# A change to a kernel

A Trainium2 kernel in raw Bass. Each change is traced through the code before it is run; then its result is given, and at the end why.

## The inputs

From the reference program:

~~~python
D_MODEL = 1024
BATCH = 1
SEQ = 256
DEPTH = 2
HEAD_DIM = 64
ROPE_THETA = 10000.0
NORM_EPS = 1e-6
Q_BLOCK = 128
D_FF = 2816
A_HEADS = 4
IDX_HEADS = 4
IDX_DIM = 64
DSA_TOPK_MAX = 256
B_HEADS = 4
MOBA_BLOCK = 256
MOBA_TOPK = 3
C_HEADS = 8
C_GROUPS = 2
C_REP = C_HEADS // C_GROUPS
CMP_BLOCK = 32
CMP_STRIDE = 16
CMP_HIDDEN = 128
SLC_BLOCK = 64
SLC_TOPN = 16
WINDOW = 512
FORCE_SCORE = 1e30
N_BRANCH = 3
A_WIDTH = A_HEADS * HEAD_DIM
B_WIDTH = B_HEADS * HEAD_DIM
C_WIDTH = C_HEADS * HEAD_DIM
IN_SIZES = (A_WIDTH, 2 * HEAD_DIM, IDX_HEADS * IDX_DIM, IDX_DIM, IDX_HEADS, 3 * B_WIDTH, C_WIDTH, 6 * C_GROUPS * HEAD_DIM, 3 * C_HEADS, N_BRANCH * D_MODEL)
IN_COLS = sum(IN_SIZES)
kernel_name = 'hybrid_dsa_moba_nsa_macaron'
_drawn_inputs = setup_inputs
def setup_inputs(seed: int = 0) -> dict:
    key = jax.random.key(seed)
    k = jax.random.split(key, 22)
    L, D = DEPTH, D_MODEL
    def nrm(kk, shape, fan_in):
        return jax.random.normal(kk, shape, jnp.float32) * (fan_in ** -0.5)
    def gain(kk, shape):
        return 1.0 + 0.05 * jax.random.normal(kk, shape, jnp.float32)
    cmp_in = CMP_BLOCK * HEAD_DIM
    return {
        'x': jax.random.normal(k[0], (BATCH, SEQ, D), jnp.float32),
        'ffn1_norm': gain(k[1], (L, D)),
        'ffn1_w_gate': nrm(k[2], (L, D, D_FF), D),
        'ffn1_w_up': nrm(k[3], (L, D, D_FF), D),
        'ffn1_w_down': nrm(k[4], (L, D_FF, D), D_FF),
        'mix_norm': gain(k[5], (L, D)),
        'w_in': nrm(k[6], (L, D, IN_COLS), D),
        'cmp_pos_k': 0.1 * jax.random.normal(k[7], (L, CMP_BLOCK, HEAD_DIM), jnp.float32),
        'cmp_w1_k': nrm(k[8], (L, cmp_in, CMP_HIDDEN), cmp_in),
        'cmp_w2_k': nrm(k[9], (L, CMP_HIDDEN, HEAD_DIM), CMP_HIDDEN),
        'cmp_pos_v': 0.1 * jax.random.normal(k[10], (L, CMP_BLOCK, HEAD_DIM), jnp.float32),
        'cmp_w1_v': nrm(k[11], (L, cmp_in, CMP_HIDDEN), cmp_in),
        'cmp_w2_v': nrm(k[12], (L, CMP_HIDDEN, HEAD_DIM), CMP_HIDDEN),
        'w_branch_a': nrm(k[13], (L, A_WIDTH, D), A_WIDTH),
        'w_branch_b': nrm(k[14], (L, B_WIDTH, D), B_WIDTH),
        'w_branch_c': nrm(k[15], (L, C_WIDTH, D), C_WIDTH),
        'w_out': nrm(k[16], (L, D, D), D),
        'ffn2_norm': gain(k[17], (L, D)),
        'ffn2_w_gate': nrm(k[18], (L, D, D_FF), D),
        'ffn2_w_up': nrm(k[19], (L, D, D_FF), D),
        'ffn2_w_down': nrm(k[20], (L, D_FF, D), D_FF),
        'final_norm': gain(k[21], (D,)),
    }
def setup_inputs(seed=0):
    import zlib
    import numpy as np
    out = dict(_drawn_inputs(seed))
    spreads = {}
    factors = {'cmp_pos_k': 8.0}
    for name, (base, spread) in spreads.items():
        noise = np.random.default_rng([zlib.crc32(name.encode()), seed]).standard_normal(out[name].shape)
        drawn = base * np.exp(spread * noise) if base else spread * noise
        out[name] = jnp.asarray(drawn.astype(out[name].dtype))
    for name, factor in factors.items():
        out[name] = (out[name] * factor).astype(out[name].dtype)
    return out
~~~

## The kernel

This version passes the check below. Parts that the changes do not touch are left out, as marked.

~~~python
from contextlib import ExitStack
import numpy as np
import concourse.bass as bass
from concourse import mybir
F32 = mybir.dt.float32
F32R = mybir.dt.float32r
BF16 = mybir.dt.bfloat16
ALU = mybir.AluOpType
ACT = mybir.ActivationFunctionType
AX_X = mybir.AxisListType.X
ds = bass.ds
P = 128
SEQ, D, DFF, DEPTH = 256, 1024, 2816, 2
NT = SEQ // P
KD = D // P
HD = 64
EPS = 1e-6
ATT_SCALE = HD ** -0.5
IDX_SCALE = (4 * HD) ** -0.5
TOPK = SEQ // 4
NCMP, CMP_STRIDE, CMP_BLOCK = 15, 16, 32
CPAD = 16
BIG = 1e30
FILL = -3.0e38
TAKEN = -3.4e38
A_Q, A_K, A_V, I_Q, I_K, I_W = 0, 256, 320, 384, 640, 704
B_Q, B_K, B_V, C_Q = 708, 964, 1220, 1476
C_KC, C_VC, C_KS, C_VS, C_KW, C_VW, C_G, M_G = 1988, 2116, 2244, 2372, 2500, 2628, 2756, 2780
NPROJ = M_G
LASTU = NPROJ - 5 * 512
SLAB = 2048
FSTEP = 256
NSTEP = DFF // FSTEP
FFN_SLABS = 3 * NSTEP
MIX_SLABS = 33
LAYER_SLABS = 2 * FFN_SLABS + MIX_SLABS
M_CK, M_CV = 13, 14
S_CK, S_CV = FFN_SLABS + M_CK, FFN_SLABS + M_CV
LAYER_SPLITS = LAYER_SLABS - 2
M_BR, M_WO = 25, 29
QBLK = {"A": 0, "I": 2, "B": 4, "R": 6}
KBLK = {"A": 0, "I": 1, "B": 2, "S": 4, "W": 6}
NQB, NKB, NRB = 10, 8, 18
ROPE = {
# ... lines 45 to 51 left out
FILLS = [((0, 1), ("qs", 0), ("qs", 1)), ((2, 3), ("k", 0), ("q", 2)), ((4, 5), ("q", 3), ("k", 1)),
# ... lines 53 to 55 left out
NFILL = len(FILLS) + 2
T1 = 5
PAIRS = ["I", "C", "B", "S0", "S1", "W0", "W1", "A"]
NPOS = len(PAIRS) + 2
V_STEPS = 184
SETUP_WARM, SETUP_G = 1, 17
def build(nc, x_in, ffn1_w_gate, ffn1_w_up, ffn1_w_down, w_in, cmp_w1_k, cmp_w2_k, cmp_w1_v, cmp_w2_v,
# ... lines 63 to 65 left out
    with ctx:
        def sb(name, shape, dt=F32):
            return ctx.enter_context(nc.sbuf_tensor(name, shape, dt))
        def sem(name):
            return ctx.enter_context(nc.semaphore(name))
# ... lines 71 to 74 left out
        ht_hi = sb("ht_hi", [P, KD, SEQ], F32R)
        ht_lo = sb("ht_lo", [P, KD, SEQ], F32R)
# ... lines 77 to 83 left out
        gr = sb("gates", [P, NT * 3 * D])
# ... lines 85 to 128 left out
        ps = ctx.enter_context(nc.psum_tensor("ps", [P, 8, 512], F32))
# ... lines 130 to 167 left out
        gate_t = sem("gate_t")
# ... lines 169 to 174 left out
        ot_ps = sem("ot_ps")
        ot_h = sem("ot_h")
        y_ps = sem("y_ps")
# ... lines 178 to 180 left out
        def of(s):
            return s if isinstance(s, tuple) else (0, s)
        def slot(s):
            return of(s)[1] % 3
        def wait_raw(eng, l, s):
            i, c = of(s)
            eng.wait_ge(raw_in[c % 3], l * (32 * LAYER_SLABS // 3) + i * 32 + 32 * (c // 3 + 1))
        def wait_used(eng, l, s):
            i, c = of(s)
            eng.wait_ge(slab_used, l * LAYER_SLABS + i * 3 + (c + 1 + 3))
        def splits(c):
            return c - (c > S_CK) - (c > S_CV)
        def wait_hi(eng, l, s):
            i, c = of(s)
            eng.wait_ge(hi_done, l * LAYER_SPLITS + i * 3 + splits(c) + 1)
        def wait_lo(eng, l, s):
            i, c = of(s)
            eng.wait_ge(lo_done, l * LAYER_SPLITS + i * 3 + splits(c) + 1 + 3)
        def apart(eng):
            eng.sem_inc(waited, 1)
        def wait_step(eng, l, name):
            eng.wait_ge(v_step, l * V_STEPS + at_step[name])
        def score_views(t):
            if t == 0:
                return ps[:, 4, :].rearrange("p (h c) -> p h c", h=4)
            return ps[:, 2:4, :].rearrange("p b (h c) -> p (b h) c", h=2)
        def prob_view(b, t):
            a, w = (0, P) if t == 0 else (512, SEQ)
            return prob[:, b, a:a + 4 * w].rearrange("p (h c) -> p h c", h=4)
        def heads_of(pair):
            if pair == "A":
                return QBLK["A"], KBLK["A"], 0, lambda h: A_V, A_Q
            if pair == "I":
                return QBLK["I"], KBLK["I"], 0, None, None
            if pair == "B":
                return QBLK["B"], KBLK["B"], 1, lambda h: B_V + h * HD, B_Q
            g = int(pair[1])
            v = C_VS if pair[0] == "S" else C_VW
            return QBLK["R"] + 2 * g, KBLK[pair[0]] + g, 0, lambda h: v + g * HD, C_Q + g * 4 * HD
        PT_FILLS = [(0, 0), (1, 0), (1, 1)]
        def fills_before(e):
            return 0 if e <= 1 else 1 + 3 * (e - 2)
        PT_LAYER = fills_before(len(PAIRS))
        def act_parts(i):
            if isinstance(i, int) and i == NSTEP - 1:
                return [h[:, KD - 2:KD, :].rearrange("p j c -> p (j c)") for h in (ht_hi, ht_lo)]
            return [h[:, :, :].rearrange("p j c -> p (j c)") for h in (at_hi, at_lo)]
        PT_ACT = 1 + 2 * (len(PAIRS) - 2)
        def acts_before(e):
            return 0 if e <= 1 else 1 + 2 * (e - 2)
        def copy_fill(copy, f):
            bank = 4 + f % 4
            if f >= len(FILLS):
                v = f - len(FILLS)
                src = ps[:, bank, :].rearrange("p (g c) -> p g c", g=2)
                copy(kvs[0:64, v, :, :], src[0:64], 1.0)
                copy(kvs[64:P, v, :, 0:SEQ - 1], src[64:P, :, 1:SEQ], 1.0)
                return
            (k0, b0), (k1, b1) = FILLS[f][1:]
            if k0 == "n":
                copy(qn_t[:, b0:b0 + 2, :].rearrange("p b c -> p (b c)"), ps[:, bank, :], ATT_SCALE)
                return
            if k0 == k1 != "k":
                copy(q_t[:, b0:b0 + 2, :].rearrange("p b c -> p (b c)"), ps[:, bank, :], ATT_SCALE if k0 == "qs" else 1.0)
                return
            for j, (kind, b) in enumerate(FILLS[f][1:]):
                src = ps[:, bank, j * SEQ:(j + 1) * SEQ]
                if kind == "k":
                    copy(k_t[0:64, b, 0, :], src[0:64], 1.0)
# ... lines 250 to 252 left out
        def table_loads():
            for n, w in enumerate((cmp_w2_k, cmp_w2_k, cmp_w2_v)):
                yield w2_all[:, :, n, :], w.rearrange("l p d -> p l d")
            yield cos_s[:, :, :], cos_t.rearrange("(t p) c -> p t c", p=P)
            yield sin_s[:, :, :], sin_t.rearrange("(t p) c -> p t c", p=P)
        TABLE_DMAS = 5
        block = ctx.enter_context(nc.Block())
        @block.vector
        def _(dve):
            count = [0]
            def step(ins, name=None):
                count[0] += 1
                ins.then_inc(v_step, 1)
                if name is not None:
                    at_step[name] = count[0]
            def own(l):
                dve.wait_ge(v_step, l * V_STEPS + count[0])
            def convert(l, s, w=SLAB):
                wait_raw(dve, l, s)
                wait_hi(dve, l, s)
                i, c = of(s)
                wait_used(dve, l, (i, c - 3))
                n = slot(s)
                nc.vector.tensor_tensor(wlo[:, n, 0:w], raw[:, n, 0:w], whi[:, n, 0:w].bitcast(F32),
                                        ALU.subtract).then_inc(lo_done, 1)
            def prep(l, n, banks, blocks=range(4)):
                for k in [2 * b + j for b in blocks for j in range(2)]:
                    if k % 2 == 0:
                        dve.wait_ge(hth, (l * 3 + n) * KD + k + 2)
                    src = ps[:, banks[(k // 2) % 2], (k % 2) * SEQ:(k % 2 + 1) * SEQ]
                    nc.vector.scalar_tensor_tensor(ht_lo[:, k, :], src, gains[:, n * KD + k:n * KD + k + 1],
                                                   ht_hi[:, k, :].bitcast(F32), ALU.mult,
                                                   ALU.subtract).then_inc(htl, 1)
            def residual(l, n, bank0, factor, last_slab, banks=None):
                for g in range(4):
                    if g == 2 and banks:
# ... lines 289 to 300 left out
            def products(l, f, i):
                r = l * 2 + f
                for t in range(NT):
                    dve.wait_ge(silu_done, r * (2 * NSTEP) + i * 2 + t + 1)
                    if not (isinstance(i, int) and i == 0):
                        dve.wait_ge(at_ps, r * NSTEP + i)
                    bank = t + (6 if isinstance(i, int) and i == 0 else 0)
                    nc.vector.scalar_tensor_tensor(act[:, t, :], ps[:, bank, FSTEP:2 * FSTEP], rstd[:, t:t + 1],
                                                   sg[:, t, :], ALU.mult, ALU.mult).then_inc(act_done, 1)
            def act_rest(l, f, i):
                dve.wait_ge(ath, (l * 2 + f) * NSTEP + i + 1)
                hi, lo = act_parts(i)
                nc.vector.tensor_tensor(lo, ps[:, 2, :], hi.bitcast(F32), ALU.subtract).then_inc(atl, 1)
            def ffn(l, f):
                n, s0 = 2 * f, f * (FFN_SLABS + MIX_SLABS)
# ... lines 316 to 326 left out
                def one(i):
                    r, c = (0, 3 * i) if isinstance(i, int) else (i, 0)
                    convert(l, (r, s0 + c + 1))
                    convert(l, (r, s0 + c + 2))
                    products(l, f, i)
                    convert(l, (r, s0 + c + 3))
                    act_rest(l, f, i)
# ... lines 334 to 362 left out
            def fill_out(l, f):
                dve.wait_ge(fill_ps, l * NFILL + f + 1)
                copy_fill(lambda o, i, k: step(nc.vector.tensor_scalar(o, i, k, None, ALU.mult)), f)
                at_step["fill", f] = count[0]
            def cmp_windows(l):
                dve.wait_ge(fill_a, l * 7 + 7)
                dve.wait_ge(mix_ready, l * 2 + 2)
                own(l)
                for v in range(2):
                    for g in range(2):
                        for a in range(2):
                            win = kvs[:, v, g, 16 * a:16 * a + CMP_STRIDE * NCMP]\
                                .rearrange("p (n j r) -> p j n r", j=8, r=2)[:, :, :, 0]
                            o = cmpm[:, v, 8 * a:8 * a + 8, g * CPAD:g * CPAD + NCMP]
                            pb = pos_c[:, v, 8 * a:8 * a + 8].unsqueeze(2).broadcast_to([P, 8, NCMP])
                            step(nc.vector.tensor_tensor(o, win, pb, ALU.add), ("windows",))
# ... lines 379 to 396 left out
            def compressed_out(l):
                dve.wait_ge(cmp_ps, l * 2 + 2)
                src = ps[:, 7, 64:96].rearrange("p (g c) -> p g c", g=2)
                step(nc.vector.tensor_copy(kc_t[0:64, :, 0, :], src[0:64]))
                step(nc.vector.tensor_copy(kc_t[64:P, :, 1, :], src[64:P]), ("kc",))
                vb = ps[:, 7, 96:160].unsqueeze(1).broadcast_to([P, 8, HD])
                step(nc.vector.tensor_tensor(v_blk[:, :, :], vb, hsel[:, :].unsqueeze(2).broadcast_to([P, 8, HD]),
                                             ALU.mult), ("v_blk",))
            def maxima(l, e):
                pair, b = PAIRS[e], e % 2
                own(l)
                for t in range(NT):
                    dve.wait_ge(sc_ps, l * 16 + 2 * e + t + 1)
                    if pair == "C":
                        continue
                    step(nc.vector.tensor_reduce(nmax[:, b, 4 * t:4 * t + 4], score_views(t), AX_X, ALU.max,
                                                 negate=True), ("max", e))
                if pair == "C":
                    sc = ps[:, 4, 0:256].rearrange("p (h c) -> p h c", h=16)
                    step(nc.vector.tensor_reduce(nmax[:, b, :], sc, AX_X, ALU.max, negate=True))
                    own(l)
                    o = prob[:, b, 0:256].rearrange("p (h c) -> p h c", h=16)
                    step(nc.vector.tensor_tensor(o, sc, nmax[:, b, :].unsqueeze(2).broadcast_to([P, 16, CPAD]),
                                                 ALU.add), ("max", e))
# ... lines 421 to 460 left out
            def index_scores(l):
                dve.wait_ge(exp_done, l * len(PAIRS) + 1)
                for t in range(NT):
                    wv = work[:, 0:P] if t == 0 else work[:, P:3 * P]
                    for h in range(4):
                        own(l)
                        step(nc.vector.scalar_tensor_tensor(
                            wv, prob_view(0, t)[:, h, :], pr[:, t, I_W + h:I_W + h + 1],
                            cmask[:, t, 0:(t + 1) * P] if h == 0 else wv, ALU.mult, ALU.add), ("index",))
# ... lines 470 to 479 left out
                    own(l)
                    step(nc.vector.tensor_scalar(sel_b[:, :], work[:, :], TAKEN, -BIG, ALU.not_equal, ALU.mult),
                         ("selected",))
            def branch_out(l, br, order, pieces=range(4)):
                for g in pieces:
                    half, t = g // 2, g % 2
                    if g < 3:
                        dve.wait_ge(y_ps, l * 9 + order * 3 + g + 1)
                    else:
                        wait_used(dve, l, FFN_SLABS + (M_BR, M_BR + 2, M_BR + 3)[order])
                    dve.wait_ge(gate_ready, l * 12 + 4 * br + 2 * half + t + 1)
                    gv = gate[:, t, br, half * 512:(half + 1) * 512]
                    bank = g + (4 if order == 1 else 0)
                    step(nc.vector.tensor_tensor(gv, ps[:, bank, :], gv, ALU.mult), ("gated", br, g))
                    if order == 2:
                        own(l)
                        dve.wait_ge(zsum, l * 4 + g + 1)
                        step(nc.vector.tensor_tensor(gv, gv, gate[:, t, 1, half * 512:(half + 1) * 512],
                                                     ALU.add), ("z", g))
            def turned_rest(l, n):
                k, bank = 2 * (n % 4), 4 + n % 4
                dve.wait_ge(ot_h, l * 8 + n + 1)
                step(nc.vector.tensor_tensor(ht_lo[:, k:k + 2, :].rearrange("p k c -> p (k c)"), ps[:, bank, :],
                                             ht_hi[:, k:k + 2, :].rearrange("p k c -> p (k c)").bitcast(F32),
                                             ALU.subtract), ("turned", n))
            def mixer(l):
                S = FFN_SLABS
# ... lines 507 to 521 left out
                convert(l, S + 15)
                compress(l)
                convert(l, S + 16)
                rounds = [0, 1, 3, 2, 3, 3, 4, 0, 0, 0]
                done = 0
                for e in range(NPOS):
                    if 1 <= e - 2:
                        normed(l, e - 2)
                    if 2 <= e - 1 < len(PAIRS):
                        dve.wait_ge(pt_ps, l * PT_LAYER + fills_before(e - 1) + 2)
                        dve.wait_ge(o_ps, l * 7 + e - 2)
                        step(nc.vector.tensor_copy(p_t[:, 1, :], ps[:, 6, :]), ("pt", e - 1))
                    if e == 1:
                        compressed_out(l)
                    if 0 < e < len(PAIRS):
                        maxima(l, e)
                    if e == 1:
                        index_scores(l)
                    convert(l, S + 17 + e)
                    for _ in range(rounds[e]):
                        select_round(l, done)
                        done += 1
                assert done == 16
                for n in range(4):
                    turned_rest(l, n)
                convert(l, S + 27)
                branch_out(l, 1, 0)
                convert(l, S + 28)
                convert(l, S + 29)
                branch_out(l, 2, 1)
                branch_out(l, 0, 2, range(0, 3))
                turned_rest(l, 4)
                branch_out(l, 0, 2, range(3, 4))
                turned_rest(l, 5)
                convert(l, S + 30)
                for n in range(6, 8):
                    turned_rest(l, n)
                for m in range(31, 34):
                    convert(l, S + m)
                residual(l, 1, 0, 1.0, S + 32, (4, 5))
            dve.sem_inc(lo_done, 3)
            nc.vector.memset(k_t[:, :, :, :], 0.0).then_inc(setup_v, 1)
            dve.wait_ge(setup_pe, 1)
            nc.vector.tensor_copy(cols[:, :], ps[:, 0, 0:112]).then_inc(setup_v, 1)
            dve.wait_ge(setup_g, SETUP_G)
            convert(0, 0)
# ... lines 568 to 579 left out
        def _(pool):
            n = [0]
            def step(ins):
                n[0] += 1
                ins.then_inc(setup_g, 1)
            def own():
                pool.wait_ge(setup_g, n[0])
# ... lines 587 to 618 left out
            def layer_gains(l):
                nc.gpsimd.tensor_copy(gains.rearrange("p (n k) -> p n k", n=3),
                                      cols[:, 0:48].rearrange("p (n c) -> p n c", n=3)[:, :, ds(l * KD, KD)])\
                    .then_inc(cur_ready, 1)
            def mixer_constants(l):
                pool.wait_ge(tables_in, TABLE_DMAS * 16)
                nc.gpsimd.tensor_copy(pos_c, cols[:, 48:112].rearrange("p (v c) -> p v c", v=2)[:, :, ds(l * 16, 16)])\
                    .then_inc(mix_ready, 1)
                nc.gpsimd.tensor_copy(cur[:, 3 * KD + 32:].unsqueeze(1),
                                      w2_all[:, ds(l, 1), :, :].rearrange("p a b c -> p a (b c)"))\
                    .then_inc(mix_ready, 1)
            def norm(p):
                pool.wait_ge(ssq_done, p * NT + NT)
                apart(pool)
                nc.gpsimd.tensor_scalar(msq[:, :], ssq[:, :], 1.0 / D, EPS, ALU.mult, ALU.add).then_inc(rstd_ready, 1)
                pool.wait_ge(rstd_ready, p * 3 + 1)
                nc.gpsimd.tensor_tensor(rstd[:, :], msq[:, :], mhalf[:, :], ALU.pow).then_inc(rstd_ready, 1)
                pool.wait_ge(rstd_ready, p * 3 + 2)
                apart(pool)
                nc.gpsimd.tensor_scalar(hrstd[:, :], rstd[:, :], 0.5, None, ALU.mult).then_inc(rstd_ready, 1)
            with pool.Fori(0, DEPTH) as l:
                pool.wait_ge(htl, l * 3 * KD)
                layer_gains(l)
                norm(l * 3)
                mixer_constants(l)
                norm(l * 3 + 1)
                for w in range(6):
                    for t in range(NT):
                        pool.wait_ge(gate_t, l * 12 + 2 * w + t + 1)
                        apart(pool)
                        gv = gate[:, t, w // 2, (w % 2) * 512:(w % 2 + 1) * 512]
                        nc.gpsimd.tensor_scalar(gv, gv, 0.5, 0.5, ALU.mult, ALU.add).then_inc(gate_ready, 1)
                for g in range(4):
                    half, t = g // 2, g % 2
                    wait_step(pool, l, ("gated", 2, g))
                    a, b = (gate[:, t, br, half * 512:(half + 1) * 512] for br in (1, 2))
                    nc.gpsimd.tensor_tensor(a, a, b, ALU.add).then_inc(zsum, 1)
# ... lines 656 to 658 left out
            apart(pool)
            nc.gpsimd.tensor_scalar(msq[:, :], last_ms[:, 0:2], EPS, None, ALU.add).then_inc(rstd_ready, 1)
            for t in range(NT):
                pool.wait_ge(ssq_done, p * NT + 3 + t)
# ... lines 663 to 669 left out
        def _(eng):
# ... lines 671 to 675 left out
            def convert(l, s, w=SLAB):
                wait_raw(eng, l, s)
                i, c = of(s)
                wait_used(eng, l, (i, c - 3))
                n = slot(s)
                nc.scalar.activation(whi[:, n, 0:w], raw[:, n, 0:w], ACT.Copy).then_inc(hi_done, 1)
            def squares(p):
                for t in range(NT):
                    nc.scalar.activation(p_t[:, t, :].bitcast(BF16), x[:, t, :], ACT.Square,
                                         accum_out=ssq[:, t:t + 1]).then_inc(ssq_done, 1)
            def prep(l, n, banks, blocks=range(4)):
                for k in [2 * b + j for b in blocks for j in range(2)]:
                    eng.wait_ge(xt_ps, (l * 3 + n) * 4 + k // 2 + 1)
                    src = ps[:, banks[(k // 2) % 2], (k % 2) * SEQ:(k % 2 + 1) * SEQ]
                    nc.scalar.activation(ht_hi[:, k, :], src, ACT.Copy,
                                         scale=gains[:, n * KD + k:n * KD + k + 1]).then_inc(hth, 1)
                if 3 in blocks:
                    squares(l * 3 + n)
            def silu(l, f, i, first):
                r, s0 = l * 2 + f, f * (FFN_SLABS + MIX_SLABS)
                wait_used(eng, l, s0 + 1 if first else s0 + 3 * i if isinstance(i, int) else (i, s0))
                for t in range(NT):
                    if not first:
                        eng.wait_ge(act_done, r * (2 * NSTEP) + i * 2 + t - 1)
                    nc.scalar.activation(sg[:, t, :], ps[:, t + (6 if first else 0), 0:FSTEP], ACT.Silu,
                                         scale=rstd[:, t:t + 1]).then_inc(silu_done, 1)
            def act_round(l, f, i):
                eng.wait_ge(at_ps, (l * 2 + f) * NSTEP + i + 1)
                nc.scalar.activation(act_parts(i)[0], ps[:, 2, :], ACT.Copy).then_inc(ath, 1)
# ... lines 705 to 721 left out
                def one(i):
                    r, c = (0, 3 * i) if isinstance(i, int) else (i, 0)
                    convert(l, (r, s0 + c + 1))
                    convert(l, (r, s0 + c + 2))
                    silu(l, f, i, False)
                    convert(l, (r, s0 + c + 3))
                    act_round(l, f, i)
# ... lines 729 to 733 left out
            def project_out(l, u):
                w = 512 if u < 5 else LASTU
                wait_used(eng, l, FFN_SLABS + (2 * u + 1 if u < 5 else 10))
                for t in range(NT):
                    nc.scalar.activation(pr[:, t, u * 512:u * 512 + w], ps[:, 2 * (u % 2) + t, 0:w], ACT.Copy,
                                         scale=rstd[:, t:t + 1]).then_inc(proj_done, 1)
            def gates(l, w):
                wait_used(eng, l, FFN_SLABS + (12 if w == 0 else 16 + 2 * (w - 1)))
                for t in range(NT):
                    nc.scalar.activation(gate[:, t, w // 2, (w % 2) * 512:(w % 2 + 1) * 512], ps[:, t, :], ACT.Tanh,
                                         scale=hrstd[:, t:t + 1]).then_inc(gate_t, 1)
            def exps(l, e):
                pair, b = PAIRS[e], e % 2
                if pair == "I":
                    for t in range(NT):
                        eng.wait_ge(sc_ps, l * 16 + 2 * e + t + 1)
                        ins = nc.scalar.activation(prob_view(b, t), score_views(t), ACT.Relu, scale=IDX_SCALE)
                    ins.then_inc(exp_done, 1)
                    return
                wait_step(eng, l, ("max", e))
                if pair == "C":
                    pv = prob[:, b, 0:256]
                    nc.scalar.activation(pv, pv, ACT.Exp).then_inc(exp_done, 1)
                    return
                if e == 2:
                    wait_step(eng, l, ("index",))
                for t in range(NT):
                    for h in range(4):
                        ins = nc.scalar.activation(prob_view(b, t)[:, h, :], score_views(t)[:, h, :], ACT.Exp,
                                                   bias=nmax[:, b, 4 * t + h:4 * t + h + 1],
                                                   accum_out=den[:, b, 4 * t + h:4 * t + h + 1])
                ins.then_inc(exp_done, 1)
            def prob_out(l, e, f):
                eng.wait_ge(pt_ps, l * PT_LAYER + fills_before(e) + f + 1)
                if e > 1:
                    eng.wait_ge(o_ps, l * 7 + e - 1)
                w = 256 if PAIRS[e] == "C" else 512
                nc.scalar.activation(p_t[:, f, 0:w], ps[:, 5, 0:w], ACT.Copy).then_inc(pt_a, 1)
            def turned(l, n):
                k, bank = 2 * (n % 4), 4 + n % 4
                eng.wait_ge(ot_ps, l * 8 + n + 1)
                nc.scalar.activation(ht_hi[:, k:k + 2, :].rearrange("p k c -> p (k c)"), ps[:, bank, :],
                                     ACT.Copy).then_inc(ot_h, 1)
            def mixer(l):
                S = FFN_SLABS
# ... lines 779 to 788 left out
                for f in range(0, NFILL, 2):
                    eng.wait_ge(fill_ps, l * NFILL + f + 1)
                    copy_fill(lambda o, i, k: copied.append(nc.scalar.activation(o, i, ACT.Copy, scale=k)), f)
                    copied.pop().then_inc(fill_a, 1)
                    copied.clear()
                gates(l, 0)
                convert(l, S + 15)
                wait_step(eng, l, ("gelu arg",))
                nc.scalar.activation(hid3[:, :], hid2[:, :], ACT.Tanh, scale=0.7978845608028654).then_inc(gelu_t, 1)
                convert(l, S + 16)
                for e in range(NPOS):
                    if e in (2, 4, 6, 8):
                        gates(l, e // 2)
                    if 1 <= e - 1 < len(PAIRS):
                        prob_out(l, e - 1, 0)
                    convert(l, S + 17 + e)
                    if 2 <= e - 1 < len(PAIRS):
                        prob_out(l, e - 1, 2)
                    if e < len(PAIRS):
                        exps(l, e)
                gates(l, 5)
                for n in range(4):
                    turned(l, n)
                for m in range(27, 30):
                    convert(l, S + m)
                for n in range(4, 6):
                    turned(l, n)
                convert(l, S + 30)
                for n in range(6, 8):
                    turned(l, n)
                for m in range(31, 35):
                    convert(l, S + m)
            def warm_up():
                nc.scalar.activation(warm[:, :], mhalf[:, 0:1], ACT.Copy).then_inc(warmed, 1)
            copied = []
            eng.wait_ge(setup_g, SETUP_WARM)
# ... lines 825 to 839 left out
        def _(pe):
            def three(o, xh, xl, wh, wl, start, stop):
                nc.tensor.matmul(o, xh, wh, start=start, stop=False)
                nc.tensor.matmul(o, xh, wl, start=False, stop=False)
                return nc.tensor.matmul(o, xl, wh, start=False, stop=stop)
            def ready(l, s):
                wait_hi(pe, l, s)
                wait_lo(pe, l, s)
            def prep(l, n, banks, blocks=range(4)):
                for b in blocks:
                    pe.wait_ge(x_new, (l * 3 + n) * 4 + 2 * (b // 2) + 2)
                    if b >= 2:
                        pe.wait_ge(htl, (l * 3 + n) * KD + 2 * (b - 1))
                    for j in range(2):
                        for t in range(NT):
                            ins = nc.tensor.transpose(ps[:, banks[b % 2], j * SEQ + t * P:j * SEQ + (t + 1) * P],
                                                      x[:, t, (2 * b + j) * P:(2 * b + j + 1) * P], ident[:, :])
                    ins.then_inc(xt_ps, 1)
            def wide(l, s, k0, nk, banks, width, kstart, kstop, first=False, n=0, halfway=None):
                ready(l, s)
                wv = whi[:, slot(s), 0:nk * width].rearrange("p (k c) -> p k c", k=nk)
                wr = wlo[:, slot(s), 0:nk * width].rearrange("p (k c) -> p k c", k=nk)
                for kk in range(nk):
                    k = k0 + kk
                    if halfway and kk == nk // 2:
                        halfway()
                    if first:
                        pe.wait_ge(htl, (l * 3 + n) * KD + k + 1)
                    for t in range(NT):
                        ins = three(ps[:, banks[t], 0:width], ht_hi[:, k, t * P:(t + 1) * P],
                                    ht_lo[:, k, t * P:(t + 1) * P], wv[:, kk, :], wr[:, kk, :],
                                    k == kstart, k == kstop)
                ins.then_inc(slab_used, 1)
            def tall(l, s, hi, lo, k0, bank0, start, stop, signal=None, between={}):
                ready(l, s)
                wv = whi[:, slot(s), :].rearrange("p (j c) -> p j c", j=2)
                wr = wlo[:, slot(s), :].rearrange("p (j c) -> p j c", j=2)
                for g in range(4):
                    half, t = g // 2, g % 2
                    if g in between:
                        between[g]()
                    for j in range(2):
                        ins = three(ps[:, bank0 + g, :], hi[:, k0 + j, t * P:(t + 1) * P],
                                    lo[:, k0 + j, t * P:(t + 1) * P], wv[:, j, half * 512:(half + 1) * 512],
                                    wr[:, j, half * 512:(half + 1) * 512], start and j == 0, stop and j == 1)
                    if g == 3:
                        ins.then_inc(slab_used, 1)
                    elif signal is not None:
                        ins.then_inc(signal, 1)
            def gate_up(l, f, i, first=False, halfway=None):
                r, s0 = l * 2 + f, f * (FFN_SLABS + MIX_SLABS)
                if not first:
                    pe.wait_ge(act_done, r * (2 * NSTEP) + i * 2)
                for a in range(2):
                    s = s0 + a if first else s0 + 3 * i - 1 + a if isinstance(i, int) else (i, s0 - 1 + a)
                    wide(l, s, 4 * a, 4, (6, 7) if first else (0, 1), 512, 0, KD - 1, first, 2 * f,
                         halfway if a == 0 else None)
            def turn(l, f, i):
                r = l * 2 + f
                pe.wait_ge(act_done, r * (2 * NSTEP) + i * 2 + 2)
                for j in range(2):
                    for t in range(NT):
                        ins = nc.tensor.transpose(ps[:, 2, j * SEQ + t * P:j * SEQ + (t + 1) * P],
                                                  act[:, t, j * P:(j + 1) * P], ident[:, :])
                ins.then_inc(at_ps, 1)
            def down(l, f, i, s, start=False, between={}):
                pe.wait_ge(atl, (l * 2 + f) * NSTEP + i + 1)
                if isinstance(i, int) and i == NSTEP - 1:
                    tall(l, s, ht_hi, ht_lo, KD - 2, 4, False, True, sub_out, between)
                else:
                    tall(l, s, at_hi, at_lo, 0, 4, start, False, None, between)
# ... lines 911 to 953 left out
            def compress(l, v):
                s = FFN_SLABS + M_CK + v
                wait_raw(pe, l, s)
                w1 = raw[:, slot(s), :].rearrange("p (j c) -> p j c", j=16)
                for j in range(16):
                    ins = nc.tensor.matmul(ps[:, 7, 32 * v:32 * v + 32], w1[:, j, :], cmpm[:, v, j, :],
                                           start=j == 0, stop=j == 15)
                ins.then_inc(slab_used, 1)
            def scores(l, e):
                pair = PAIRS[e]
                if e:
                    pe.wait_ge(exp_done, l * len(PAIRS) + e)
                qb, kb, kstep, _, _ = heads_of(pair) if pair != "C" else (0,) * 5
                if pair == "A":
# ... lines 968 to 1000 left out
            def turn_probs(l, e, f):
                pair, b = PAIRS[e], e % 2
                if f == 0:
                    pe.wait_ge(exp_done, l * len(PAIRS) + e + 1)
                if pair == "C":
                    for t in range(NT):
                        ins = nc.tensor.transpose(ps[:, 5, t * P:(t + 1) * P], prob[:, b, t * P:(t + 1) * P],
                                                  ident[:, :])
                    ins.then_inc(pt_ps, 1)
                    return
                if f == 1 and PAIRS[e - 1] == "C":
                    wait_step(pe, l, ("norm", e - 1))
                if f == 2:
                    pe.wait_ge(pt_a, l * PT_ACT + acts_before(e) + 1)
                t, kt = PT_FILLS[f]
                for h in range(4):
                    ins = nc.tensor.transpose(ps[:, 6 if f == 1 else 5, h * P:(h + 1) * P],
                                              prob_view(b, t)[:, h, kt * P:(kt + 1) * P], ident[:, :])
                ins.then_inc(pt_ps, 1)
            def weighted(l, e):
                pair = PAIRS[e]
                pe.wait_ge(pt_a, l * PT_ACT + acts_before(e + 1))
                if e > 1:
                    wait_step(pe, l, ("pt", e))
                    wait_step(pe, l, ("norm", e - 1))
                if pair == "C":
                    for t in range(NT):
                        ins = nc.tensor.matmul(ps[:, 7 - t, :], p_t[:, 0, t * P:(t + 1) * P],
                                               v_blk[:, :, :].rearrange("p h c -> p (h c)"), start=True, stop=True)
                    ins.then_inc(o_ps, 1)
                    return
                vcol = heads_of(pair)[3]
                for t in range(NT):
                    for h in range(4):
                        for f, (ft, kt) in enumerate(PT_FILLS):
                            if ft != t:
                                continue
                            ins = nc.tensor.matmul(ps[:, 7, (t * 4 + h) * HD:(t * 4 + h + 1) * HD],
                                                   p_t[:, f, h * P:(h + 1) * P],
                                                   pr[:, kt, vcol(h):vcol(h) + HD], start=kt == 0, stop=kt == t,
                                                   skip_group_check=True)
                ins.then_inc(o_ps, 1)
            def turn_out(l, n):
                for j in range(2):
                    for t in range(NT):
                        k = 2 * (n % 4) + j
                        if n < 4:
                            c0 = (B_Q + k * P) if k < 2 else (C_Q + (k - 2) * P) if k < 6 else (A_Q + (k - 6) * P)
                            src = pr[:, t, c0:c0 + P]
                        else:
                            src = gate[:, t, 0, k * P:(k + 1) * P]
                        ins = nc.tensor.transpose(ps[:, 4 + n % 4, j * SEQ + t * P:j * SEQ + (t + 1) * P], src,
                                                  ident[:, :])
                ins.then_inc(ot_ps, 1)
            def mixer(l):
                S = FFN_SLABS
                for u in range(5):
# ... lines 1058 to 1060 left out
                    for a in range(2):
                        wide(l, S + 2 * u + a, 4 * a, 4, banks, 512, 0, KD - 1, u == 0, 1,
                             (lambda: prep(l, 1, (2, 3), [2, 3])) if u == a == 0 else None)
                pe.wait_ge(proj_done, l * 12 + 8)
                wide(l, S + 10, 0, KD, (2, 3), LASTU, 0, KD - 1)
                wait_step(pe, l, ("rope", 3))
                for f in range(T1):
                    if f == 0:
                        pe.wait_ge(proj_done, l * 12 + 10)
                    fill(l, f)
                wide(l, S + 11, 0, 4, (0, 1), 512, 0, KD - 1)
                pe.wait_ge(proj_done, l * 12 + 12)
                wait_step(pe, l, ("rope", 5))
                for f in range(T1, NFILL):
                    fill(l, f)
                wide(l, S + 12, 4, 4, (0, 1), 512, 0, KD - 1)
                wait_step(pe, l, ("windows",))
                compress(l, 0)
                compress(l, 1)
                def compressed():
                    wait_step(pe, l, ("hidden",))
                    nc.tensor.matmul(ps[:, 7, 64:96], w2k, hid[:, 0:32], start=True, stop=True).then_inc(cmp_ps, 1)
                    nc.tensor.matmul(ps[:, 7, 96:160], hid_v[:, :, :].rearrange("p h c -> p (h c)"), w2v, start=True,
                                     stop=True).then_inc(cmp_ps, 1)
                wait_step(pe, l, ("fill", 9))
                pe.wait_ge(fill_a, l * 7 + 7)
                for e in range(NPOS):
                    if e == 1:
                        wait_step(pe, l, ("v_blk",))
                    if 1 <= e - 1 < len(PAIRS):
                        turn_probs(l, e - 1, 0)
                        if e - 1 > 2:
                            turn_probs(l, e - 1, 1)
                    if e < len(PAIRS):
                        scores(l, e)
                    if e - 1 == 2:
                        turn_probs(l, e - 1, 1)
                    if 2 <= e - 1 < len(PAIRS):
                        turn_probs(l, e - 1, 2)
                    if e % 2 == 0:
                        pe.wait_ge(gate_t, l * 12 + e + 2)
                    wide(l, S + 15 + e, 4 * (e % 2), 4, (0, 1), 512, 0, KD - 1)
                    if e == 0:
                        compressed()
                    if 1 <= e - 1 < len(PAIRS):
                        weighted(l, e - 1)
                wait_step(pe, l, ("norm", len(PAIRS) - 1))
                for n in range(4):
                    turn_out(l, n)
                pe.wait_ge(gate_t, l * 12 + 12)
                wait_step(pe, l, ("turned", 0))
                tall(l, S + 25, ht_hi, ht_lo, 0, 0, True, True, y_ps)
                wait_step(pe, l, ("turned", 3))
                tall(l, S + 26, ht_hi, ht_lo, 2, 4, True, False)
                tall(l, S + 27, ht_hi, ht_lo, 4, 4, False, True, y_ps)
                wait_step(pe, l, ("gated", 1, 3))
                def turn_z(n):
                    wait_step(pe, l, ("z", 1 if n < 6 else 3))
                    turn_out(l, n)
                tall(l, S + 28, ht_hi, ht_lo, 6, 0, True, True, y_ps, {3: lambda: turn_z(4)})
                turn_z(5)
                wait_step(pe, l, ("gated", 0, 3))
                for a in range(4):
                    if a == 1:
                        turn_z(6)
                        turn_z(7)
                    wait_step(pe, l, ("turned", 4 + a))
                    if a < 3:
                        tall(l, S + 29 + a, ht_hi, ht_lo, 2 * a, 0, a == 0, False)
                    else:
                        tall(l, S + 32, ht_hi, ht_lo, 6, 0, False, True, sub_out,
                             {3: lambda: prep(l, 2, (4, 5), [0])})
                prep(l, 2, (4, 5), [1])
            pe.sem_inc(slab_used, 3)
            pe.wait_ge(rows_in, 16)
            pe.wait_ge(setup_g, 5)
            nc.tensor.transpose(ps[:, 0, 0:112], rows[:, :], ident[0:112, 0:112]).then_inc(setup_pe, 1)
            with pe.Fori(0, DEPTH) as l:
                ffn(l, 0)
                mixer(l)
                ffn(l, 1)
        @block.sync
        def _(sp):
            def load(l, s, parts):
                i, c = of(s)
                before = c - 3
                if before in (S_CK, S_CV):
                    wait_used(sp, l, before)
                else:
                    b = splits(before) if before >= 0 else before
                    sp.wait_ge(lo_done, l * LAYER_SPLITS + i * 3 + b + 1 + 3)
                for dst, src in parts:
                    sp.dma_start(dst, src).then_inc(raw_in[slot(s)], 16)
            def rows_cols(w, l, r0, nk, c0, n):
                v = w[ds(l, 1), ds(r0, nk * P), ds(c0, n)]
                return v.rearrange("a (k p) c -> p (a k) c", p=P)
            def slab(s, nk):
                return lambda w: raw[:, slot(s), 0:nk * w].rearrange("p (k c) -> p k c", k=nk)
            def load_gate_up(l, s, wg, wu, a, col):
                v = slab(s, 4)(512)
                load(l, s, [(v[:, :, 0:FSTEP], rows_cols(wg, l, 512 * a, 4, col, FSTEP)),
                            (v[:, :, FSTEP:], rows_cols(wu, l, 512 * a, 4, col, FSTEP))])
            def load_halves(l, s, w, r0, nk, c0, n):
                v = slab(s, nk)(n)
                h = nk // 2
                load(l, s, [(v[:, 0:h, :], rows_cols(w, l, r0, h, c0, n)),
                            (v[:, h:nk, :], rows_cols(w, l, r0 + h * P, h, c0, n))])
            def ffn(l, f, wg, wu, wd):
                s0 = f * (FFN_SLABS + MIX_SLABS)
                for a in range(2):
                    load_gate_up(l, s0 + a, wg, wu, a, 0)
                with sp.Fori(1, NSTEP) as i:
                    for a in range(2):
                        load_gate_up(l, (i, s0 - 1 + a), wg, wu, a, i * FSTEP)
                    load_halves(l, (i, s0 + 1), wd, i * FSTEP - FSTEP, 2, 0, D)
                load_halves(l, s0 + FFN_SLABS - 1, wd, DFF - FSTEP, 2, 0, D)
            def mixer(l):
                S = FFN_SLABS
# ... lines 1179 to 1206 left out
_INS = ["x", "ffn1_w_gate", "ffn1_w_up", "ffn1_w_down", "w_in", "cmp_w1_k", "cmp_w2_k", "cmp_w1_v", "cmp_w2_v",
        "w_branch_a", "w_branch_b", "w_branch_c", "w_out", "ffn2_w_gate", "ffn2_w_up", "ffn2_w_down", "final_norm"]
_ROWS = ["ffn1_norm", "mix_norm", "ffn2_norm", "cmp_pos_k", "cmp_pos_v"]
def rope_tables():
    half = HD // 2
    inv = np.float32(10000.0) ** (-np.arange(half, dtype=np.float32) / np.float32(half))
    ang = np.arange(SEQ, dtype=np.float32)[:, None] * inv[None, :].astype(np.float32)
    c, s = np.cos(ang).astype(np.float32), np.sin(ang).astype(np.float32)
    return np.concatenate([c, c], 1), np.concatenate([-s, s], 1)
def kernel(**inputs):
# ... lines 1217 to 1223 left out
    for name, a in given:
        arrays[f"in_{name}_dram"] = a
        args.append(nc.dram_tensor(f"in_{name}_dram", a.shape, mybir.dt.from_np(a.dtype), kind="ExternalInput").ap())
    args.append(nc.dram_tensor("out_0_dram", (1, SEQ, D), F32, kind="ExternalOutput").ap())
# ... lines 1228 to 1231 left out
~~~

## The check

Each version is built for the chip and then run in the instruction-level simulator with its race detector on. The run must end, and the outputs must be finite and agree with the reference within bounds. A version can fail by a data race, a semaphore race, a deadlock, NaN or inf, wrong values, a read of memory that it has not written, or a refusal by the build. The simulator fills memory that was never written with NaN and refuses most reads of bytes that still belong to an earlier tile. The race detector takes semaphore waits and drains, with what follows from them, as order. Queue order serves between TensorE's matmuls and transposes, except in the row-tile case below; on another engine it does not order a compute instruction's write after an earlier compute instruction's read, whatever the distance. It also counts as data races, when nothing orders them, two engines on one PSUM bank and 32-partition quadrant, reads included; two matmuls from different row tiles of one tiling mode into one bank and quadrant; and two Pool instructions in which different Q7 cores both read or both write the same 16 partitions, the cores being counted from each operand's start partition. A wait on an engine's compute instruction covers its earlier compute instructions. Most reads of SBUF or PSUM bytes last written under another tensor's name are refused, padding included.

## Change 1, to the kernel above

~~~diff
--- before.py
+++ after.py
@@ -221,6 +221,8 @@
         def fills_before(e):
             return 0 if e <= 1 else 1 + 3 * (e - 2)
         PT_LAYER = fills_before(len(PAIRS))
+        def y_bank(g):
+            return (g + 2) % 4
         def act_parts(i):
             if isinstance(i, int) and i == NSTEP - 1:
                 return [h[:, KD - 2:KD, :].rearrange("p j c -> p (j c)") for h in (ht_hi, ht_lo)]
@@ -489,7 +491,7 @@
                         wait_used(dve, l, FFN_SLABS + (M_BR, M_BR + 2, M_BR + 3)[order])
                     dve.wait_ge(gate_ready, l * 12 + 4 * br + 2 * half + t + 1)
                     gv = gate[:, t, br, half * 512:(half + 1) * 512]
-                    bank = g + (4 if order == 1 else 0)
+                    bank = (y_bank(g), 4 + g, g)[order]
                     step(nc.vector.tensor_tensor(gv, ps[:, bank, :], gv, ALU.mult), ("gated", br, g))
                     if order == 2:
                         own(l)
@@ -531,7 +533,7 @@
                         dve.wait_ge(pt_ps, l * PT_LAYER + fills_before(e - 1) + 2)
                         dve.wait_ge(o_ps, l * 7 + e - 2)
                         step(nc.vector.tensor_copy(p_t[:, 1, :], ps[:, 6, :]), ("pt", e - 1))
-                    if e == 1:
+                    if e == 0:
                         compressed_out(l)
                     if 0 < e < len(PAIRS):
                         maxima(l, e)
@@ -547,12 +549,13 @@
                 convert(l, S + 27)
                 branch_out(l, 1, 0)
                 convert(l, S + 28)
+                branch_out(l, 2, 1, range(0, 2))
                 convert(l, S + 29)
-                branch_out(l, 2, 1)
+                branch_out(l, 2, 1, range(2, 4))
                 branch_out(l, 0, 2, range(0, 3))
                 turned_rest(l, 4)
+                turned_rest(l, 5)
                 branch_out(l, 0, 2, range(3, 4))
-                turned_rest(l, 5)
                 convert(l, S + 30)
                 for n in range(6, 8):
                     turned_rest(l, n)
@@ -806,9 +809,9 @@
                         prob_out(l, e - 1, 2)
                     if e < len(PAIRS):
                         exps(l, e)
-                gates(l, 5)
                 for n in range(4):
                     turned(l, n)
+                gates(l, 5)
                 for m in range(27, 30):
                     convert(l, S + m)
                 for n in range(4, 6):
@@ -870,7 +873,7 @@
                                     ht_lo[:, k, t * P:(t + 1) * P], wv[:, kk, :], wr[:, kk, :],
                                     k == kstart, k == kstop)
                 ins.then_inc(slab_used, 1)
-            def tall(l, s, hi, lo, k0, bank0, start, stop, signal=None, between={}):
+            def tall(l, s, hi, lo, k0, bank0, start, stop, signal=None, between={}, bank_of=lambda g: g):
                 ready(l, s)
                 wv = whi[:, slot(s), :].rearrange("p (j c) -> p j c", j=2)
                 wr = wlo[:, slot(s), :].rearrange("p (j c) -> p j c", j=2)
@@ -879,7 +882,7 @@
                     if g in between:
                         between[g]()
                     for j in range(2):
-                        ins = three(ps[:, bank0 + g, :], hi[:, k0 + j, t * P:(t + 1) * P],
+                        ins = three(ps[:, bank0 + bank_of(g), :], hi[:, k0 + j, t * P:(t + 1) * P],
                                     lo[:, k0 + j, t * P:(t + 1) * P], wv[:, j, half * 512:(half + 1) * 512],
                                     wr[:, j, half * 512:(half + 1) * 512], start and j == 0, stop and j == 1)
                     if g == 3:
@@ -1082,6 +1085,10 @@
                     nc.tensor.matmul(ps[:, 7, 64:96], w2k, hid[:, 0:32], start=True, stop=True).then_inc(cmp_ps, 1)
                     nc.tensor.matmul(ps[:, 7, 96:160], hid_v[:, :, :].rearrange("p h c -> p (h c)"), w2v, start=True,
                                      stop=True).then_inc(cmp_ps, 1)
+                def outputs_turned():
+                    wait_step(pe, l, ("norm", len(PAIRS) - 1))
+                    for n in range(4):
+                        turn_out(l, n)
                 wait_step(pe, l, ("fill", 9))
                 pe.wait_ge(fill_a, l * 7 + 7)
                 for e in range(NPOS):
@@ -1099,34 +1106,33 @@
                         turn_probs(l, e - 1, 2)
                     if e % 2 == 0:
                         pe.wait_ge(gate_t, l * 12 + e + 2)
-                    wide(l, S + 15 + e, 4 * (e % 2), 4, (0, 1), 512, 0, KD - 1)
                     if e == 0:
                         compressed()
+                    wide(l, S + 15 + e, 4 * (e % 2), 4, (0, 1), 512, 0, KD - 1,
+                         halfway=outputs_turned if e == NPOS - 1 else None)
                     if 1 <= e - 1 < len(PAIRS):
                         weighted(l, e - 1)
-                wait_step(pe, l, ("norm", len(PAIRS) - 1))
-                for n in range(4):
-                    turn_out(l, n)
-                pe.wait_ge(gate_t, l * 12 + 12)
                 wait_step(pe, l, ("turned", 0))
-                tall(l, S + 25, ht_hi, ht_lo, 0, 0, True, True, y_ps)
+                tall(l, S + 25, ht_hi, ht_lo, 0, 0, True, True, y_ps,
+                     {2: lambda: pe.wait_ge(gate_t, l * 12 + 12)}, bank_of=y_bank)
                 wait_step(pe, l, ("turned", 3))
                 tall(l, S + 26, ht_hi, ht_lo, 2, 4, True, False)
                 tall(l, S + 27, ht_hi, ht_lo, 4, 4, False, True, y_ps)
                 wait_step(pe, l, ("gated", 1, 3))
-                def turn_z(n):
-                    wait_step(pe, l, ("z", 1 if n < 6 else 3))
-                    turn_out(l, n)
-                tall(l, S + 28, ht_hi, ht_lo, 6, 0, True, True, y_ps, {3: lambda: turn_z(4)})
-                turn_z(5)
-                wait_step(pe, l, ("gated", 0, 3))
+                def turn_z(*banks):
+                    for n in banks:
+                        wait_step(pe, l, ("z", 1 if n < 6 else 3))
+                        turn_out(l, n)
+                tall(l, S + 28, ht_hi, ht_lo, 6, 0, True, True, y_ps, {3: lambda: turn_z(4, 5)})
                 for a in range(4):
                     if a == 1:
-                        turn_z(6)
-                        turn_z(7)
+                        turn_z(6, 7)
                     wait_step(pe, l, ("turned", 4 + a))
-                    if a < 3:
-                        tall(l, S + 29 + a, ht_hi, ht_lo, 2 * a, 0, a == 0, False)
+                    if a == 0:
+                        tall(l, S + 29, ht_hi, ht_lo, 0, 0, True, False, None,
+                             {3: lambda: wait_step(pe, l, ("gated", 0, 3))})
+                    elif a < 3:
+                        tall(l, S + 29 + a, ht_hi, ht_lo, 2 * a, 0, False, False)
                     else:
                         tall(l, S + 32, ht_hi, ht_lo, 6, 0, False, True, sub_out,
                              {3: lambda: prep(l, 2, (4, 5), [0])})
~~~

### Trace

1. Hunks in order.
- `y_bank(g)`: maps g 0,1,2,3 to banks 2,3,0,1.
- `branch_out`: order 0 reads `y_bank(g)`, order 1 reads 4+g, order 2 reads g.
- DVE: `compressed_out` moves from e==1 to e==0 (bank 7 columns 64:160, `kc_t`, `v_blk`, `cmp_ps`).
- DVE: branch 2 is split around `convert(l, S + 29)`, and `turned_rest(l, 5)` goes before the last piece of branch 0.
- ACT: `gates(l, 5)` goes after `turned(l, 0..3)` (`gate_t`, banks 0 and 1, `ht_hi`).
- `tall` gains `bank_of`.
- PE: `compressed()` precedes the first `wide`. `outputs_turned` runs halfway through the last `wide`. The `gate_t` wait moves to g==2 of tall S+25. `turn_z` takes several indices, and the `gated 0,3` wait moves inside tall S+29.

2. Bank mapping. Tall S+25 writes `ps[:, 0 + bank_of(g), :]`: g=0 bank 2, g=1 bank 3, g=2 bank 0, g=3 bank 1. The DVE reads `(y_bank(g), 4 + g, g)[0]`, the same four. The g=0 to 2 waits are `y_ps >= l*9+g+1`; g=3 waits `slab_used` of M_BR=25. `tall` signals in the same g order, so the pairs match.

3. Can `compressed_out` at e=0 deadlock? DVE order: compress, convert(S+16), then a wait for `cmp_ps >= l*2+2`. PE order: compress 0 and 1, the fill waits, `scores(l, 0)`, `gate_t >= l*12+2`, then `compressed()`, which waits for `hidden`. The DVE gives `hidden` ahead of this wait as far as the printed calls show (the body of compress is left out). ACT gives `gates(l, 0)` before S+15 and the gelu tanh. Convert(S+16) needs `slab_used` through S+13, which is `compress(l, 0)`. No cycle appears.

4. Is bank 7 safe there? The DVE reads columns 64:160 after `cmp_ps` reaches 2. The next printed PE writer of bank 7 is `weighted(l, 1)` at e=2, behind `wait_step(pe, l, ("v_blk",))` at e=1. `at_step` is filled as the vector block is traced, so the moved steps renumber themselves and the total of V_STEPS is unchanged. Closed.

5. The last `wide`: e=9, NPOS-1=9. Call: `wide(l, S + 24, 4, 4, (0, 1), ...)`, so k0=4, nk=4.
- kk=0: reads `ht_hi[:, 4]`, `ht_lo[:, 4]`.
- kk=1: reads k=5.
- kk=2: `if halfway and kk == nk // 2: halfway()` fires first, so `turn_out(l, 0..3)` is issued, each ending in `ins.then_inc(ot_ps, 1)`. Then k=6 is read.
- kk=3: reads k=7, and then `ins.then_inc(slab_used, 1)`.
So `ot_ps` reaches l*8+4 before the matmuls on k=6 and k=7 are issued.

6. Who writes those bytes? ACT `turned(l, n)` has `k = 2 * (n % 4)`: n=0 writes 0:2, n=1 writes 2:4, n=2 writes 4:6, n=3 writes 6:8 of `ht_hi`. Its only wait is `eng.wait_ge(ot_ps, l * 8 + n + 1)`. For n=0,1 the last readers (wide S+23, k 0 to 3) precede the transposes on PE. For n=2, the readers of k=4,5 are kk=0,1, also before the transposes, so the `ot_ps` wait covers them. For n=3 the readers of k=6,7 come after the signalling transpose. Does any other ACT wait cover them?

7. ACT sequence before `turned(l, 3)`: at e=9 it runs `convert(l, S + 26)`, whose `wait_used` names S+23. That is the slab before the one in question. Then come `turned` 0 to 3 with `ot_ps` waits only. `gates(l, 5)` waits `FFN_SLABS + (16 + 2*4)` = S+24, exactly the missing order; formerly it stood ahead of `turned`, now it stands behind. The moved line took its wait with it. So at l=0 the ACT write of `ht_hi[:, 6:8, :]` has no order against PE's reads of `ht_hi[:, 6]` and `[:, 7]` in twelve matmuls (2 k, 2 t, 3 products).

8. Could the PE side order it instead? A PE wait between the transposes and kk=2 on something after ACT's write would order it the other way (and spoil values). There is none: `first` is false, so no `htl` wait, and `ready` ran at the top of `wide`. The matmuls and the copy are truly concurrent after `ot_ps` = 4.

9. The low half: DVE `turned_rest(l, 3)` writes `ht_lo[:, 6:8]` after `ot_h >= l*8+4`, which descends from the same `ot_ps`. Its own last `wait_used`, in convert(S+26), is S+23 too. The same gap holds there.

10. The turned banks: PE writes 4 to 7, ACT and DVE read them, and `wide` writes 0 and 1. No bank conflict from that. The `norm` 7 wait inside the halfway: the DVE runs normed(7) at e=9, and its earlier converts need no more than S+22. It then needs S+23 for convert(S+26), already done by PE. No deadlock.

11. The moved `gate_t` wait. S+25 g=0,1 use banks 2 and 3, not read by gates(5); g=2 waits `gate_t >= l*12+12`. ACT reaches gates(5) after turned 0 to 3, all fed by the halfway transposes, and after S+24 is used. Order is sound here.

12. The tail. Branch 2 pieces 0 and 1 need `y_ps` from tall S+27, whose lo is converted already. `turn_z(4, 5)` before g=3 of S+28 waits `z 1`, after every `gated 2` step, so banks 4 and 5 are free. `z 1` needs order 2 pieces 0 and 1, signalled at g=0,1. `turned_rest(l, 5)` needs ACT's turned(5), fed before g=3, so putting it ahead of the wait on S+28 is live. In S+29, banks 0 to 2 were read before the `turned 4` step, and bank 3 waits for `gated 0,3`, which needs only S+28. Closed.

13. Weighing. The bank rotation, early compression and tail are ordered as far as printed. The combination of halfway transposes with `gates(l, 5)` behind `turned` leaves `turned(l, 3)` writing `ht_hi` k=6,7 (and `turned_rest` writing `ht_lo`) while wide S+24 still reads them. The missing order holds on every schedule in layer 0; wrong gate values could follow, but the detector should name the race first. The forecast is a data race in SBUF.

Verdict before the run: it fails with a data race (chance of passing: 3 in 100).

### Result

The version failed with a data race.

~~~text
RaceCondition: Single-core race (core 0)
WRITE(ht_hi) without proper synchronization with prior op READ(ht_hi) which is PE instruction #1752, but this WRITE is only synchronized with PE instructions through #1750.
Prior Instruction I-4342 :  PE Matmult out=[dt.float32@ps_set:[[4096, 128], [1, 512]]] in=[dt.float32r@wlo_set+1024:[[6144, 128], [1, 512]], dt.float32r@ht_hi_set+1536:[[2048, 128], [1, 128]]] start_tensor_calc=False stop_tensor_calc=False tile_size=(128, 128) tile_position=(0, 0) 
Current Instruction I-2400 : ACT Activation wait:S[ot_ps]>=R[Activation_tmp_2397] out=[dt.float32r@ht_hi_set+1536:[[2048, 128], [1, 512]]] in=[dt.float32@ps_set+3584:[[4096, 128], [1, 512]], 0, 1, 0] func=ActivationFunctionType.Copy  update:S[ot_h]++1
~~~

## Trying a fix

Steps 5 to 7 found it. The write at `ht_hi_set+1536`, from bank 7 (3584 / 512), is `turned(l, 3)`; PE #1752 reads k=6 at kk=2 of `wide` S+24, past #1750. The moved `gates(l, 5)` took away the S+24 wait; a wait before `turned(l, 3)` restores it, and `ot_h` carries it to step 9's `ht_lo`.

~~~diff
--- before.py
+++ after.py
@@ -811,4 +811,6 @@
                         exps(l, e)
                 for n in range(4):
+                    if n == 3:
+                        wait_used(eng, l, S + 24)
                     turned(l, n)
                 gates(l, 5)
~~~

The wait puts both halves of k=6,7 after the last matmul of S+24: ACT directly, the DVE through `ot_h`. Copies 0 to 2 need only `ot_ps`. After the transposes PE finishes S+24 without waiting on any turned copy, so no cycle arises, and no count changes. `gates(l, 5)` keeps its place behind the copies. What remains is a fault in the early compression or the tail that this race hid, which rests partly on left-out lines; passing is likely. Chance of passing: 88 in 100.

The patched version passed the check.

The run confirms that the one added wait gives the check all the order it asked for; the patched version was not run on a chip. It cures the fault: `turned(l, 3)` now follows the last matmul of S+24. That matmul reads `ht_lo`, so the wait is one matmul more than the copy's own bytes need, and just what `turned_rest(l, 3)` needs. It gives up that copy's overlap with S+24. Issuing `turn_out(l, 3)` after the `wide` was another place. No hunk was tested alone.

## Why change 1 failed

The Trainium skill's architecture page gives the rule: engines run in parallel, and unsynchronised access to the same memory is a real hazard. A semaphore covers only what comes before its increment.

Two things protected these lines before the change: `turn_out` followed the whole last `wide`, and `gates(l, 5)` with its wait stood before `turned`. A chip could feed overwritten activations into the last gate slab; how often is not run.

The trace in hindsight. The trace's forecast was right, and steps 5 to 7 decided it.

Step 7 is false in "reads of `ht_hi[:, 6]` and `[:, 7]` in twelve matmuls": `three` uses `xh` twice and `xl` once, so eight read `ht_hi` and four read `ht_lo`. Step 5 is false in "before the matmuls on k=6 and k=7 are issued": the increment fires on completion of the transpose, and nothing holds back their issue.

Step 9's second gap, `turned_rest(l, 3)` on `ht_lo`, is real in the code though unreported; the patched version closes it through `ot_h`. Steps 3, 4 and 10 leaned on partly left-out `compress`, `scores` and `normed`. The pass of the patched version, which keeps the bank rotation, the early `compressed_out` and the tail, supports them together.

To carry over. When producers are hoisted into the middle of a matmul loop, check that what their signal releases does not overwrite operands the loop's remaining trips still read, unless another wait orders it after those reads. When a call is moved later on another engine, list the waits it takes away from the calls it used to precede.
